# A change to a kernel

A Trainium2 kernel in raw Bass. Each change is traced through the code before it is run; then its result is given, and at the end why.

## The inputs

From the reference program:

~~~python
D_MODEL = 1024
BATCH = 1
SEQ = 512
DEPTH = 2
HEAD_DIM = 64
ROPE_THETA = 10000.0
RMS_EPS = 1e-6
Q_BLOCK = 128
NEG_INF = -1e30
FORCE = 1e30
POOL_WINDOWS = (2, 4, 8, 16)
POOL_GROUPS = len(POOL_WINDOWS)
POOL_GROUP_DIM = D_MODEL // 16
POOL_DIM = POOL_GROUPS * POOL_GROUP_DIM
POOL_MAXW = max(POOL_WINDOWS)
NSA_HEADS = D_MODEL // 128
NSA_KV_GROUPS = 2
NSA_HPG = NSA_HEADS // NSA_KV_GROUPS
NSA_DIM = NSA_HEADS * HEAD_DIM
NSA_KV_DIM = NSA_KV_GROUPS * HEAD_DIM
CMP_BLOCK = 32
CMP_STRIDE = 16
CMP_HIDDEN = 256
SEL_BLOCK = 64
SEL_COUNT = 16
WINDOW = 512
MOBA_HEADS = 4
MOBA_DIM = MOBA_HEADS * HEAD_DIM
MOBA_BLOCK = 256
MOBA_TOPK = 3
D_FF = ((8 * D_MODEL + 3 * 256 - 1) // (3 * 256)) * 256
IN_SIZES = (POOL_DIM, NSA_DIM, 6 * NSA_KV_DIM, 3 * NSA_HEADS, 3 * MOBA_DIM, 3 * D_MODEL)
IN_COLS = sum(IN_SIZES)
kernel_name = "hybrid_pool_nsa_moba_block"
_drawn_inputs = setup_inputs
def setup_inputs(seed: int = 0) -> dict:
    key = jax.random.key(seed)
    ks = jax.random.split(key, 20)
    f32 = jnp.float32
    def nrm(k, shape, s):
        return jax.random.normal(k, shape, f32) * s
    return {
        "x": nrm(ks[0], (BATCH, SEQ, D_MODEL), 1.0),
        "attn_norm": 1.0 + nrm(ks[1], (DEPTH, D_MODEL), 0.05),
        "w_in": nrm(ks[2], (DEPTH, D_MODEL, IN_COLS), D_MODEL ** -0.5),
        "b_in": nrm(ks[3], (DEPTH, IN_COLS), 0.02),
        "pool_w": nrm(ks[4], (DEPTH, POOL_GROUPS, POOL_GROUP_DIM, POOL_GROUP_DIM), POOL_GROUP_DIM ** -0.5),
        "pool_scale": 1.0 + nrm(ks[5], (DEPTH, POOL_DIM), 0.05),
        "cmp_pos": nrm(ks[6], (DEPTH, 2, CMP_BLOCK, HEAD_DIM), 0.1),
        "cmp_w1": nrm(ks[7], (DEPTH, 2, CMP_BLOCK * HEAD_DIM, CMP_HIDDEN), (CMP_BLOCK * HEAD_DIM) ** -0.5),
        "cmp_b1": nrm(ks[8], (DEPTH, 2, CMP_HIDDEN), 0.02),
        "cmp_w2": nrm(ks[9], (DEPTH, 2, CMP_HIDDEN, HEAD_DIM), CMP_HIDDEN ** -0.5),
        "cmp_b2": nrm(ks[10], (DEPTH, 2, HEAD_DIM), 0.02),
        "w_br_pool": nrm(ks[11], (DEPTH, POOL_DIM, D_MODEL), POOL_DIM ** -0.5),
        "w_br_nsa": nrm(ks[12], (DEPTH, NSA_DIM, D_MODEL), NSA_DIM ** -0.5),
        "w_br_moba": nrm(ks[13], (DEPTH, MOBA_DIM, D_MODEL), MOBA_DIM ** -0.5),
        "w_out": nrm(ks[14], (DEPTH, D_MODEL, D_MODEL), D_MODEL ** -0.5),
        "ffn_norm": 1.0 + nrm(ks[15], (DEPTH, D_MODEL), 0.05),
        "w_gate": nrm(ks[16], (DEPTH, D_MODEL, D_FF), D_MODEL ** -0.5),
        "w_up": nrm(ks[17], (DEPTH, D_MODEL, D_FF), D_MODEL ** -0.5),
        "w_down": nrm(ks[18], (DEPTH, D_FF, D_MODEL), D_FF ** -0.5),
        "final_norm": 1.0 + nrm(ks[19], (D_MODEL,), 0.05),
    }
def setup_inputs(seed=0):
    import zlib
    import numpy as np
    out = dict(_drawn_inputs(seed))
    spreads = {}
    factors = {'cmp_pos': 2.688, 'cmp_b1': 8.0, 'cmp_b2': 7.329}
    for name, (base, spread) in spreads.items():
        noise = np.random.default_rng([zlib.crc32(name.encode()), seed]).standard_normal(out[name].shape)
        drawn = base * np.exp(spread * noise) if base else spread * noise
        out[name] = __import__('jax').numpy.asarray(drawn.astype(out[name].dtype))
    for name, factor in factors.items():
        out[name] = (out[name] * factor).astype(out[name].dtype)
    return out
~~~

## The kernel

This version passes the check below. Parts that the changes do not touch are left out, as marked.

~~~python
from contextlib import ExitStack
import concourse.bass as bass
from concourse import mybir
ALU = mybir.AluOpType
ACT = mybir.ActivationFunctionType
AX = mybir.AxisListType
F32 = mybir.dt.float32
F32R = mybir.dt.float32r
BF16 = mybir.dt.bfloat16
ds = bass.ds
P = 128
D = 1024
S = 512
LAYERS = 2
DK = D // P
QT = S // P
HD = 64
FF = 2816
FT = FF // P
EPS = 1e-6
NEG = -1e30
QSCALE = HD ** -0.5
# ... lines 23 to 28 left out
RING = 4
C_F1, C_MIX, C_AT, C_BR, C_OUT, C_GU, C_DN, NCH = 0, 18, 30, 50, 58, 66, 110, 132
MIX = "GkkkkGvGvvvG"
MIX_G = MIX.count("G")
# ... lines 33 to 38 left out
VTILES = [c for c, t in enumerate(F1) if t[1] == "v"]
NG_COL, NG, GT_W = 1536, 24, 32
BG_COL = 2328
# ... lines 42 to 48 stand in the diff
    at = {}
    def place(name, shape, dt, offset):
        at[name] = offset
        return nc.alloc_sbuf_tensor_at(name, shape, dt, offset=base + offset)
    x = place("x", [P, DK, S], F32, 0)
    h_hi = place("h_hi", [P, DK, S], F32R, 16 * KB)
    h_lo = place("h_lo", [P, DK, S], F32R, 32 * KB)
# ... lines 56 to 60 left out
    act_hi = place("act_hi", [P, FT, S], F32R, 80 * KB)
    act_lo = place("act_lo", [P, FT, S], F32R, 124 * KB)
    gates = place("gates", [P, 24, S], F32, 80 * KB)
# ... lines 64 to 69 stand in the diff
    cmp_blo = place("cmp_blo", [P, 2, 16, 2 * NCMP], F32R, 112 * KB)
    cmp_bhi = place("cmp_bhi", [P, 2, 16, 2 * NCMP], F32R, 120 * KB)
# ... lines 72 to 77 left out
    probs = place("probs", [P, 2, S], F32, 156 * KB)
# ... lines 79 to 104 left out
    rstd = place("rstd", [P, S], F32, 184 * KB)
    ssq = place("ssq", [P, S], F32, 186 * KB)
    tmp = place("tmp", [P, 2, S], F32, 188 * KB)
    kon = place("kon", [P, NK], F32, 192 * KB)
    o = 192 * KB + 4 * 1576
    vec = place("vec", [P, NV], F32, o); o += 4 * 168
    sw = place("sw", [P, NSW], F32, o); o += 4 * NSW
    ng_hi = place("ng_hi", [P, DK * NG], F32R, o); o += 4 * 192
    ng_lo = place("ng_lo", [P, DK * NG], F32R, o); o += 4 * 192
    k16 = place("k16", [P, 2, P], BF16, o); o += 512
# ... lines 115 to 122 left out
    epsb = place("epsb", [P, 8], F32, o); o += 32
    fn = place("fn", [P, 8], F32, o); o += 32
    o_end = base + o
    ident = kon[:, K_ID:K_ID + P]
    ones = kon[:, K_ONE:K_ONE + P]
    cos = kon[:, K_COS:K_COS + S]
    sin = kon[:, K_SIN:K_SIN + S]
    cm_neg = kon[:, K_CM0:K_CM0 + QT * NC_PAD].rearrange("p (q n) -> p q n", q=QT)
    cm_one = kon[:, K_CM1:K_CM1 + QT * NC_PAD].rearrange("p (q n) -> p q n", q=QT)
    assert o_end <= nc.sbuf_usable_end, o_end - nc.sbuf_usable_end
    with ExitStack() as ctx:
        def sem(name):
# ... lines 135 to 144 stand in the diff
        w_used = sem("w_used")
        x_ready = sem("x_ready")
# ... lines 147 to 152 stand in the diff
        ng_done = sem("ng_done")
        lin_evac = sem("lin_evac")
# ... lines 155 to 210 left out
        gu_evac = sem("gu_evac")
# ... lines 212 to 218 left out
        pool_self = sem("pool_self")
        br_part = sem("br_part")
        eps_set = sem("eps_set")
# ... lines 222 to 224 left out
        class Chain:
            def __init__(self, eng, s, l, per_layer):
                self.eng, self.s, self.base, self.k, self.per = eng, s, l * per_layer, 0, per_layer
            def link(self, ins):
                ins.then_inc(self.s, 1)
                self.k += 1
                self.eng.wait_ge(self.s, self.base + self.k)
            def enter(self, i, n, step, first=0):
                self.outer = (self.base, self.k, n, step, first)
                self.base = self.base + i * step
                self.k -= first * step
            def leave(self):
                base, k, n, step, first = self.outer
                assert self.k - k == step - first * step, (self.s, self.k - k)
                self.base, self.k = base, k + n * step
            def end(self):
                assert self.k == self.per, (self.s, self.k)
        def flat_rows(dram, i):
            return dram[ds(i, 1)].rearrange("a p n -> p (a n)")
        def settle(eng):
            eng.sem_inc(passed, 1)
        def flat(ap):
            return ap.rearrange("p a s -> p (a s)")
# ... lines 248 to 261 stand in the diff
                            slot = (first + j) % RING
                            sp.wait_ge(w_used, NCH * l + RING * i + (first + j + 1))
                            sp.dma_start(w_raw[:, slot, :], flat_rows(weights, NCH * l + RING * i + (first + j))
                                         ).then_inc(raw_in[slot], 16)
                def stack_tokens(kv):
                    if kv == 0:
                        sp.wait_ge(roped, 11 * l + 1)
                    else:
                        sp.wait_ge(y_done, NLIN * l + 2)
                        sp.wait_ge(cb_ready, 2 * l + 1)
                    for g in range(2):
                        src = cmp_src[HD * g:HD * g + HD, kv, :]
                        sp.dma_start(cmp_x[0:HD, g, :], src).then_inc(cx_in, 16)
                        sp.dma_start(cmp_x[HD:P, g, 0:S - 1], src[:, 1:S]).then_inc(cx_in, 16)
                def load_one(c, i=None):
                    at_c = NCH * l + c if i is None else NCH * l + RING * i + c
                    sp.wait_ge(w_used, at_c + 1)
                    sp.dma_start(w_raw[:, c % RING, :], flat_rows(weights, at_c)).then_inc(raw_in[c % RING], 16)
                def stage(s, q_src, kv_tile, heads):
                    sp.dma_start(st_q[:, s, :], q_src).then_inc(staged[s], 16)
                    for half, g in enumerate(heads):
                        sp.dma_start(st_k[HD * half:HD * half + HD, s, :],
                                     ks[HD * g:HD * g + HD, kv_tile, :]).then_inc(staged[s], 16)
                        sp.dma_start(st_v[:, s, :, HD * half:HD * half + HD],
                                     vs[:, :, kv_tile, HD * g:HD * g + HD]).then_inc(staged[s], 16)
                def turn(i, q_srcs, kv_tiles, heads):
                    for j in range(RING):
                        load_one(C_AT + RING + j, i)
                        if j % 2:
# ... lines 291 to 297 stand in the diff
                stack_tokens(1)
                loads(20, 4)
                loads(24, 8)
                sp.wait_ge(roped, 11 * l + 11)
                sp.wait_ge(v_ready, 4 * l + 4)
# ... lines 303 to 306 left out
                for g, turns in ((0, (0, 1)), (1, (1, 3))):
                    with sp.Fori(*turns) as i:
# ... lines 309 to 313 left out
                loads(56, 76)
            for n in range(DK):
                sp.wait_ge(fin_done, n + 1)
                sp.dma_start(out[:, n, :], x[:, n, :]).then_inc(stored, 16)
            sp.wait_ge(stored, 16 * DK)
        @block.tensor
        def _(pe):
            pe.sem_inc(w_used, RING)
            pe.sem_inc(ms_done, 1)
# ... lines 323 to 329 stand in the diff
                return nc.tensor.matmul(dst, top, lo, start=False, stop=last, skip_group_check=skip)
            def column_tile(slot, dst, hi, lo, k0=0, k1=DK, each=None):
                for k in range(k0, k1):
                    if each is not None:
                        each(k)
# ... lines 335 to 343 stand in the diff
                    if n >= 2:
                        pe.wait_ge(v_ready, 4 * l + n - 1)
# ... lines 346 to 349 left out
                for c in range(18):
                    pe.wait_ge(w_ready, NCH * l + c + 1)
                    if c >= 4:
# ... lines 353 to 360 stand in the diff
                pe.wait_ge(lin_evac, NLIN * l + 15)
                for k in range(DK):
                    mm = split_product(bank[2][0:NG, :], ng_hi[:, k * NG:k * NG + NG], ng_lo[:, k * NG:k * NG + NG],
                                       h_hi[:, k, :], h_lo[:, k, :], k == 0, k == DK - 1)
                mm.then_inc(ng_done, 1)
                def hidden_chunk(c, kv, q):
                    pe.wait_ge(w_ready, NCH * l + c + 1)
# ... lines 368 to 374 left out
                    mm.then_inc(w_used, 1)
# ... lines 376 to 383 left out
                for m, kind in enumerate(MIX):
                    c = C_MIX + m
                    if kind == "G":
                        pe.wait_ge(w_ready, NCH * l + c + 1)
                        pe.wait_ge(lin_evac, NLIN * l + 19 + gate_n - 3)
                        column_tile(c % RING, bank[(19 + gate_n) % 4][:], h_hi, h_lo).then_inc(w_used, 1)
# ... lines 390 to 493 left out
                def gate_steps(i, t):
                    j, k0 = t // 4, 2 * (t % 4)
                    c = C_AT + j
                    if k0 == 0:
                        pe.wait_ge(w_ready, NCH * l + RING * i + (c + 1))
# ... lines 499 to 503 left out
                    if k0 == DK - 2:
                        mm.then_inc(w_used, 1)
# ... lines 506 to 530 left out
                for n in range(DK):
                    pe.wait_ge(w_ready, NCH * l + C_BR + n + 1)
                    if n >= 2:
                        pe.wait_ge(br_mul, 8 * l + n - 1)
                    each = (lambda k: pe.wait_ge(abc_ready, 8 * l + k + 1)) if n == 0 else None
# ... lines 536 to 538 left out
                    column_tile(slot, bank[b + 2][:], abc_hi, abc_lo, 6, 8, each).then_inc(w_used, 1)
                def out_products(n, k0, k1):
# ... lines 541 to 547 left out
                    if k1 == DK:
                        mm.then_inc(w_used, 1)
                for n in range(2):
                    pe.wait_ge(w_ready, NCH * l + C_OUT + n + 1)
                    out_products(n, 0, DK - 1)
                for n in range(2):
                    out_products(n, DK - 1, DK)
                for n in range(2, DK):
# ... lines 556 to 568 stand in the diff
                        mm = split_product(bank[n][:], w_top[:, slot, n * P:n * P + P],
                                           w_rem[:, slot, n * P:n * P + P], hi, lo, first, last)
                        if last and n < DK - 1:
                            mm.then_inc(dn_done, 1)
                    mm.then_inc(w_used, 1)
                def down_static(f):
                    pe.wait_ge(w_ready, NCH * l + C_DN + f + 1)
                    pe.wait_ge(f_ready, FT * l + f + 1)
                    down((C_DN + f) % RING, act_hi[:, f, :], act_lo[:, f, :], f == 0, f == FT - 1)
                down_static(0)
                down_static(1)
                with pe.Fori(0, 4) as i:
                    for j in range(4):
                        pe.wait_ge(w_ready, NCH * l + 4 * i + (C_DN + 2 + j + 1))
                        pe.wait_ge(f_ready, FT * l + 4 * i + (2 + j + 1))
                        down((C_DN + 2 + j) % RING, flat(act_hi[:, ds(4 * i + (2 + j), 1), :]),
# ... lines 585 to 604 stand in the diff
                        act.wait_ge(raw_in[slot], 16 * (NCH // RING) * l + 16 * (c // RING + 1))
                    else:
                        act.wait_ge(raw_in[slot], 16 * (NCH // RING) * l + 16 * i + 16 * (c // RING + 1))
                    nc.scalar.copy(w_top[:, slot, :], w_raw[:, slot, :]).then_inc(w_split_hi, 1)
                def norm_tile(k, norm):
                    act.wait_ge(x_ready, 16 * l + 8 * norm + k + 1)
                    if k >= 2:
                        act.wait_ge(h_ready, 16 * l + 8 * norm + k)
# ... lines 613 to 622 stand in the diff
                    act.wait_ge(cb_ready, 2 * l + kv + 1)
# ... lines 624 to 630 stand in the diff
                    if kind in ("kc", "k", "q"):
                        s = roped_n % 2
                        if roped_n >= 2:
                            act.wait_ge(roped, 11 * l + roped_n - 1)
                        if kind == "q":
                            if idx == 0:
                                act.wait_ge(qb_done, l + 1)
                            nc.scalar.activation(r_in[:, s, :], t_in, ACT.Identity, bias=qb[:, idx:idx + 1],
                                                 scale=QSCALE).then_inc(y_done, 1)
                        else:
                            nc.scalar.activation(r_in[:, s, :], t_in, ACT.Identity, bias=bias).then_inc(y_done, 1)
# ... lines 642 to 647 left out
                    elif kind == "vc":
                        nc.scalar.activation(cmp_src[:, 1, :], t_in, ACT.Identity, bias=bias).then_inc(y_done, 1)
                    elif kind == "v":
                        if idx >= 2:
                            act.wait_ge(vt_done, 4 * l + idx - 1)
                        nc.scalar.activation(vt[:, idx % 2, :], t_in, ACT.Identity, bias=bias).then_inc(y_done, 1)
                    else:
                        if idx == 1:
                            act.wait_ge(d_ready, 2 * l + 1)
                        nc.scalar.activation(pool_u[:, 16:16 + S], t_in, ACT.Identity, bias=bias).then_inc(y_done, 1)
# ... lines 658 to 664 left out
                for m, kind in enumerate(MIX):
                    prep(C_MIX + m + 2)
                    if m in (K_END + 1, V_END + 1):
                        kv = 0 if m == K_END + 1 else 1
                        act.wait_ge(gelu_t, 2 * l + kv + 1)
                        nc.scalar.activation(hid[0:2 * NCMP, 2, :], hid[0:2 * NCMP, 1, :], ACT.Tanh, scale=GELU_B).then_inc(gelu_a, 1)
                    if kind == "G":
                        act.wait_ge(lin_evac, NLIN * l + 19 + gate_n + 1)
                        nc.scalar.activation(gates[:, gate_n, :], tmp[:, (19 + gate_n) % 2, :], ACT.Tanh,
                                             bias=gb[:, gate_n + 1:gate_n + 2], scale=0.5).then_inc(y_done, 1)
# ... lines 675 to 677 left out
                    if m == 3:
                        for t in range(2):
                            act.wait_ge(py_done, 2 * l + 2)
                            nc.scalar.activation(a_out[:, t, :], bank[4 + t][:], ACT.Identity,
                                                 scale=vec[:, V_PS + t:V_PS + t + 1]).then_inc(a_ready, 1)
# ... lines 683 to 689 left out
                for pair in range(4):
                    ins = nc.scalar.copy(o_cmp[:, pair, :], bank[2 + pair][:])
                ins.then_inc(co_ready, 1)
                def exp_tile(i, t):
# ... lines 694 to 696 left out
                    nc.scalar.activation(probs[:, t % 2, 0:n], bank[t % 2][:, 0:n], ACT.Exp,
                                         bias=row_max[:, t % 2:t % 2 + 1],
                                         accum_out=row_sum[:, t // 4 % 4, 0, t % 4:t % 4 + 1]).then_inc(at_exp, 1)
                def turn(i, last):
                    for t in range(16):
# ... lines 702 to 715 left out
                        if t % 4 == 3:
                            act.wait_ge(lin_evac, NLIN * l + RING * i + (19 + MIX_G + j + 1))
                            nc.scalar.activation(flat(gates[:, ds(RING * i + (MIX_G + j), 1), :]),
                                                 tmp[:, (19 + MIX_G + j) % 2, :], ACT.Tanh,
                                                 bias=gb[:, ds(RING * i + (MIX_G + j + 1), 1)], scale=0.5
                                                 ).then_inc(y_done, 1)
                exp_tile(0, 0)
                with act.Fori(0, 4) as i:
# ... lines 724 to 729 left out
                def merged_hi(n):
                    act.wait_ge(br_sum, 8 * l + n + 1)
                    nc.scalar.activation(mg_hi[:, n, :], br_m[:, n % 2, :], ACT.Copy, scale=0.5).then_inc(br_hi, 1)
                for n in range(DK):
                    prep(C_BR + n + 2)
                    if n >= 1:
                        merged_hi(n - 1)
                merged_hi(DK - 1)
                for n in range(DK):
# ... lines 739 to 761 stand in the diff
            dve.sem_inc(h_ready, 1)
            dve.sem_inc(at_cd, 1)
            dve.sem_inc(at_o, 1)
            dve.sem_inc(at_scale, 2)
            dve.sem_inc(gu_evac, 4)
            nc.vector.memset(epsb[:], EPS).then_inc(eps_set, 1)
# ... lines 768 to 776 stand in the diff
                nc.vector.reciprocal(rstd[:], rstd[:]).then_inc(rstd_done, 1)
                dve.wait_ge(rstd_done, count)
# ... lines 779 to 785 stand in the diff
                    nc.vector.tensor_tensor(w_rem[:, slot, :], w_raw[:, slot, :], w_top[:, slot, :], ALU.subtract
                                            ).then_inc(w_ready, 1)
                def norm_tile(k, norm):
# ... lines 789 to 798 stand in the diff
                                        ).then_inc(gb_done, 1)
                dve.wait_ge(ng_w, l + 1)
                nc.vector.tensor_tensor(ng_lo[:], sw[:, W_NG:W_NG + DK * NG], ng_hi[:], ALU.subtract
# ... lines 802 to 811 left out
                def pool_difference(t):
                    dve.wait_ge(pool_sum, 2 * l + t + 1)
                    for half, total in ((0, pool_b), (1, pool_c)):
                        r = slice(HD * half, HD * half + HD)
                        order.link(nc.vector.tensor_tensor(
                            pool_d[r, t, 0:16], total[r, 16:32], kon[r, K_INV + 16 * t:K_INV + 16 * t + 16], ALU.mult))
                        nc.vector.tensor_tensor(pool_d[r, t, 0:16], pool_d[r, t, 0:16], pool_u[r, 16:32],
                                                ALU.subtract)
                        ins = nc.vector.scalar_tensor_tensor(
                            out=pool_d[r, t, 16:S], in0=total[r, 32:16 + S], scalar=kon[r, K_INVW + t:K_INVW + t + 1],
# ... lines 822 to 832 stand in the diff
                        blocks_rest(0)
                store_v(3)
# ... lines 835 to 837 left out
                nc.vector.tensor_tensor(tmp[0:NG, 0, :], bank[2][0:NG, :], rstd[0:NG, :], ALU.mult
                                        ).then_inc(lin_evac, 1)
                def gate_tile(n, i=None):
                    if i is None:
                        c, b = C_MIX + [m for m, kind in enumerate(MIX) if kind == "G"][n], (19 + n) % 4
                        dve.wait_ge(w_used, NCH * l + c + 1 + RING)
                        dve.wait_ge(y_done, NLIN * l + 19 + n - 1)
                    else:
                        j = n - MIX_G
                        b = 6 + j % 2
                        dve.wait_ge(w_used, NCH * l + RING * i + (C_AT + j + 1 + RING))
# ... lines 849 to 851 left out
                def gelu(kv):
                    c = C_MIX + (V_END if kv else K_END)
                    dve.wait_ge(w_used, NCH * l + c + 1 + RING)
# ... lines 855 to 872 left out
                for m, kind in enumerate(MIX):
# ... lines 874 to 876 left out
                    if m == 3:
                        dve.wait_ge(ngt_done, l + 1)
                        nc.vector.tensor_scalar(gt[:, :, 0:NG],
                                                bank[6][:, 0:QT * NG].rearrange("p (q g) -> p q g", q=QT), 0.5, 0.5,
                                                ALU.mult, ALU.add).then_inc(gt_ready, 1)
# ... lines 882 to 886 left out
                    if m == K_END + 2:
                        store_hidden(0)
                        dve.wait_ge(kc_done, l + 1)
                        nc.vector.tensor_scalar(kcmp[:, :, 0:NCMP],
                                                bank[4][:, 0:2 * NCMP].rearrange("p (g n) -> p g n", g=2),
                                                vec[:, V_CB2:V_CB2 + 1], None, ALU.add).then_inc(kc_ready, 1)
# ... lines 893 to 902 left out
                    if m == V_END:
                        dve.wait_ge(cs_exp, l + 1)
                        for qt in range(QT):
                            mask = cm_one[:, qt:qt + 1, :].to_broadcast([P, 8, NC_PAD])
                            ins = nc.vector.tensor_tensor(cmp_p[:, qt], cmp_p[:, qt], mask, ALU.mult)
# ... lines 908 to 920 left out
                for g in range(2):
                    for a in range(4):
                        r = slice(32 * a, 32 * a + NCMP)
                        ins = nc.vector.tensor_tensor(vcmp[r, g, HD * (a % 2):HD * (a % 2) + HD],
                                                      bank[6][r, g * HD:g * HD + HD], vec[r, V_CB2V:V_CB2V + HD],
                                                      ALU.add)
                ins.then_inc(vc_ready, 1)
# ... lines 928 to 932 left out
                def scale_head(i, h):
                    dve.wait_ge(at_pv, 80 * l + 16 * i + (4 * h + 4 + 2))
                    total, inverse, scale = (row_sum[:, h, k, :] for k in range(3))
# ... lines 936 to 940 left out
                    nc.vector.tensor_tensor(
                        o_row[:, h // 2, :, half:half + HD],
                        bank[4 + h % 2][:, 0:QT * HD].rearrange("p (q f) -> p q f", q=QT),
                        scale.unsqueeze(2).to_broadcast([P, QT, HD]), ALU.mult).then_inc(at_scale, 1)
                def turn(i, first, last):
                    for t in range(16):
# ... lines 947 to 962 left out
                        if t == 3 and not first:
# ... lines 964 to 968 left out
                            nc.vector.tensor_tensor(o, bank[5][:], o_c, ALU.add).then_inc(at_o, 1)
# ... lines 970 to 996 left out
                for n in range(DK):
                    prep(C_BR + n + 2)
                    dve.wait_ge(w_used, NCH * l + C_BR + n + 1 + RING)
                    if n >= 2:
                        dve.wait_ge(br_sum, 8 * l + n - 1)
                    for b in range(3):
                        ins = nc.vector.scalar_tensor_tensor(
                            out=br_t[:, 3 * (n % 2) + b, :], in0=gates[:, 8 * b + n, :], scalar=1.0,
                            in1=bank[3 * (n % 2) + b][:], op0=ALU.add, op1=ALU.mult)
                    ins.then_inc(br_mul, 1)
# ... lines 1007 to 1009 left out
                for n in range(DK):
                    prep(C_OUT + n + 2)
                    dve.wait_ge(w_used, NCH * l + C_OUT + n + 1 + RING)
                    nc.vector.tensor_tensor(x[:, n, :], bank[6 + n % 2][:], x[:, n, :], ALU.add).then_inc(x_ready, 1)
# ... lines 1014 to 1019 stand in the diff
                    nc.vector.tensor_tensor(flat(act_lo[:, ds(2 * i + s, 1), :]), f_a[:, s, :],
# ... lines 1021 to 1036 stand in the diff
                    else:
                        dve.wait_ge(w_used, NCH * l + NCH + RING)
                    nc.vector.tensor_tensor(x[:, n, :], bank[n][:], x[:, n, :], ALU.add).then_inc(x_ready, 1)
                order.end()
            reciprocal_root(2 * LAYERS + 1)
            for n in range(DK):
                nc.vector.scalar_tensor_tensor(out=x[:, n, :], in0=x[:, n, :], scalar=fn[:, n:n + 1], in1=rstd[:],
# ... lines 1044 to 1064 stand in the diff
                        src = cmp_x[:, :, 16 * b:16 * b + 16 * NCMP].rearrange("p g (n r) -> p r g n", r=16)[:, 0:16:2]
                        pos = vec[:, V_POS + 16 * kv + 8 * b:V_POS + 16 * kv + 8 * b + 8]
                        ins = nc.gpsimd.tensor_tensor(
                            cmp_b[:, kv, 8 * b:8 * b + 8, :].rearrange("p j (g n) -> p j g n", g=2), src,
                            pos.unsqueeze(2).unsqueeze(3).to_broadcast([P, 8, 2, NCMP]), ALU.add)
                    ins.then_inc(cb_ready, 1)
                rope_n = 0
                for c in range(18):
                    kind, idx = F1[c][1], F1[c][2]
                    if kind in ("kc", "k", "q"):
# ... lines 1075 to 1081 left out
                        nc.gpsimd.tensor_tensor(dst, r_m[:, 0, :], r_m[:, 1, :], ALU.add).then_inc(roped, 1)
# ... lines 1083 to 1085 left out
                    elif kind == "u":
                        if idx == 0:
                            for buf in (pool_u, pool_b, pool_c):
                                ins = nc.gpsimd.memset(buf[:, 0:16], 0.0)
                            order.link(ins)
                        pool.wait_ge(y_done, NLIN * l + c + 1)
                        def window(dst, src, shift):
                            return nc.gpsimd.tensor_tensor(dst[:, 16:16 + S], src[:, 16:16 + S],
                                                           src[:, 16 - shift:16 + S - shift], ALU.add)
                        order.link(window(pool_b, pool_u, 1))
                        if idx == 0:
                            window(pool_c, pool_b, 2).then_inc(pool_sum, 1)
                        else:
                            order.link(window(pool_c, pool_b, 2))
                            order.link(window(pool_b, pool_c, 4))
                            window(pool_c, pool_b, 8).then_inc(pool_sum, 1)
                blocks(1)
                for n in range(DK):
# ... lines 1104 to 1106 left out
                    pool_mul = nc.gpsimd.tensor_tensor(br_m[:, n % 2, :], br_t[:, 3 * (n % 2), :],
                                                       br_t[:, 3 * (n % 2) + 1, :], ALU.add)
                    pool_mul.then_inc(br_part, 1)
# ... lines 1110 to 1116 stand in the diff
                        pool.wait_ge(gu_evac, 44 * l + 4 * i + (2 * s + 2 + 4))
# ... lines 1118 to 1124 stand in the diff
def layout(np, a):
    mixed_gates = [C_MIX + m for m, kind in enumerate(MIX) if kind == "G"]
    hidden_chunks = [C_MIX + m for m, kind in enumerate(MIX) if kind != "G"]
    weights = np.empty((LAYERS * NCH, P, CH), np.float32)
    vectors = np.zeros((LAYERS, P, NV), np.float32)
    small = np.zeros((LAYERS, P, NSW), np.float32)
    hidden_bias = np.zeros((LAYERS, P, 512), np.float32)
    for l in range(LAYERS):
        w = weights[l * NCH:(l + 1) * NCH]
# ... lines 1134 to 1171 left out
def constants(np):
# ... lines 1173 to 1189 left out
    causal = np.where(np.arange(P)[None, :] > np.arange(P)[:, None], NEG, 0.0).astype(np.float32)
    return k, causal
def kernel(**inputs):
# ... lines 1193 to 1196 left out
    weights, vectors, small, hidden_bias = layout(np, a)
    consts, causal = constants(np)
# ... lines 1199 to 1211 left out
~~~

## The check

Each version is built for the chip and then run in the instruction-level simulator with its race detector on. The run must end, and the outputs must be finite and agree with the reference within bounds. A version can fail by a data race, a semaphore race, a deadlock, NaN or inf, wrong values, a read of memory that it has not written, or a refusal by the build. The simulator fills memory that was never written with NaN and refuses most reads of bytes that still belong to an earlier tile. The race detector takes semaphore waits and drains, with what follows from them, as order. Queue order serves between TensorE's matmuls and transposes, except in the row-tile case below; on another engine it does not order a compute instruction's write after an earlier compute instruction's read, whatever the distance. It also counts as data races, when nothing orders them, two engines on one PSUM bank and 32-partition quadrant, reads included; two matmuls from different row tiles of one tiling mode into one bank and quadrant; and two Pool instructions in which different Q7 cores both read or both write the same 16 partitions, the cores being counted from each operand's start partition. A wait on an engine's compute instruction covers its earlier compute instructions. Most reads of SBUF or PSUM bytes last written under another tensor's name are refused, padding included.

## Change 1, to the kernel above

~~~diff
--- before.py
+++ after.py
@@ -42,7 +42,8 @@
 V_AN, V_B1N, V_BNG, V_BG, V_PS, V_FN, V_CB2, V_POS, V_CB2V, NV = 0, 8, 26, 27, 51, 53, 61, 62, 94, 158
 W_NG, W_2K, W_2V, W_PW, NSW = 0, 192, 448, 576, 832
 K_ID, K_ONE, K_COS, K_SIN, K_CM0, K_CM1, K_INV, K_INVW, NK = 0, 128, 256, 768, 1280, 1408, 1536, 1568, 1570
-DVE_LINKS, POOL_LINKS = 58, 34
+POOL_SQ = 6
+DVE_LINKS, POOL_LINKS = 58, 30
 def trunk(nc, xT, weights, vectors, small, hidden_bias, consts, causal, final_norm, out):
     KB = 1024
     base = 16640
@@ -64,6 +65,7 @@
     mg_hi = place("mg_hi", [P, DK, S], F32R, 80 * KB)
     mg_lo = place("mg_lo", [P, DK, S], F32R, 96 * KB)
     sq = place("sq", [P, S], F32, 112 * KB)
+    sq_a = place("sq_a", [P, 2, S], F32, 114 * KB)
     cmp_src = place("cmp_src", [P, 2, S], F32, 104 * KB)
     cmp_x = place("cmp_x", [P, 2, S], F32, 108 * KB)
     cmp_b = place("cmp_b", [P, 2, 16, 2 * NCMP], F32, 112 * KB)
@@ -135,10 +137,13 @@
             return ctx.enter_context(nc.semaphore(name))
         bank = [ctx.enter_context(nc.psum_tensor(f"bank{b}", [P, S], F32)) for b in range(8)]
         const_in = sem("const_in")
+        x_first = sem("x_first")
+        x_rest = sem("x_rest")
         bias_in = sem("bias_in")
         ht_done = sem("ht_done")
         ht_ready = sem("ht_ready")
         small_in = sem("small_in")
+        sw_in = sem("sw_in")
         raw_in = [sem(f"raw_in{s}") for s in range(RING)]
         w_split_hi = sem("w_split_hi")
         w_ready = sem("w_ready")
@@ -147,6 +152,9 @@
         xg_done = sem("xg_done")
         h_ready = sem("h_ready")
         ssq_ready = sem("ssq_ready")
+        sq_act = sem("sq_act")
+        sq_sum = sem("sq_sum")
+        sq_used = sem("sq_used")
         ms_done = sem("ms_done")
         std_done = sem("std_done")
         rstd_done = sem("rstd_done")
@@ -248,14 +256,10 @@
         block = ctx.enter_context(nc.Block())
         @block.sync
         def _(sp):
-            sp.dma_start(x[:], xT).then_inc(const_in, 16)
-            sp.dma_start(kon[:], consts).then_inc(const_in, 16)
-            sp.dma_start(tmp[:, 0, 0:P], causal).then_inc(const_in, 16)
-            sp.dma_start(fn[:], final_norm).then_inc(const_in, 16)
+            sp.dma_start(x[:, 0:2, :], xT[:, 0:2, :]).then_inc(x_first, 16)
             with sp.Fori(0, LAYERS) as l:
                 sp.wait_ge(h_ready, 16 * l + 1)
                 sp.dma_start(vec[:], flat_rows(vectors, l)).then_inc(small_in, 16)
-                sp.dma_start(sw[:], flat_rows(small, l)).then_inc(small_in, 16)
                 def loads(first, n):
                     with sp.Fori(0, n // RING) as i:
                         for j in range(RING):
@@ -291,7 +295,9 @@
                             s = j // 2
                             sp.wait_ge(at_pv, 80 * l + 16 * i + (8 * s + 8 + 2))
                             stage(s, q_srcs[s], kv_tiles[s], heads)
-                loads(0, 16)
+                loads(0, 4)
+                sp.dma_start(sw[:], flat_rows(small, l)).then_inc(sw_in, 16)
+                loads(4, 12)
                 sp.dma_start(flat(cb1[:]), flat_rows(hidden_bias, l)).then_inc(bias_in, 16)
                 stack_tokens(0)
                 loads(16, 4)
@@ -323,7 +329,7 @@
             pe.sem_inc(at_pv, 2)
             pe.sem_inc(at_t, 2)
             pe.wait_ge(eps_set, 6)
-            pe.wait_ge(const_in, 64)
+            pe.wait_ge(const_in, 48)
             def split_product(dst, top, rem, hi, lo, first, last, skip=False):
                 nc.tensor.matmul(dst, top, hi, start=first, stop=False, skip_group_check=skip)
                 nc.tensor.matmul(dst, rem, hi, start=False, stop=False, skip_group_check=skip)
@@ -335,9 +341,11 @@
                     mm = split_product(dst, w_top[:, slot, k * P:k * P + P], w_rem[:, slot, k * P:k * P + P],
                                        hi[:, k, :], lo[:, k, :], k == k0, k == k1 - 1)
                 return mm
-            def sum_squares(count):
-                pe.wait_ge(ssq_ready, count)
-                nc.tensor.matmul(bank[7][:], ones, ssq[:], start=True, stop=True).then_inc(ms_done, 1)
+            def sum_squares(norm):
+                pe.wait_ge(ssq_ready, POOL_SQ * norm + POOL_SQ)
+                nc.tensor.matmul(bank[7][:], ones, ssq[:], start=True, stop=False)
+                pe.wait_ge(sq_sum, norm + 1)
+                nc.tensor.matmul(bank[7][:], ones, sq_a[:, 0, :], start=False, stop=True).then_inc(ms_done, 1)
             with pe.Fori(0, LAYERS) as l:
                 def turn_v(n):
                     pe.wait_ge(y_done, NLIN * l + VTILES[n] + 1)
@@ -353,8 +361,8 @@
                         pe.wait_ge(lin_evac, NLIN * l + c - 3)
                     each = (lambda k: pe.wait_ge(h_ready, 16 * l + k + 2)) if c == 0 else None
                     column_tile(c % RING, bank[c % 4][:], h_hi, h_lo, each=each).then_inc(w_used, 1)
-                    if c == 0:
-                        sum_squares(16 * l + 8)
+                    if c == 2:
+                        sum_squares(2 * l)
                     if c - 2 in VTILES:
                         turn_v(VTILES.index(c - 2))
                 pe.wait_ge(ng_split, l + 1)
@@ -556,13 +564,17 @@
                     pe.wait_ge(w_ready, NCH * l + C_OUT + n + 1)
                     pe.wait_ge(x_ready, 16 * l + 8 + n - 1)
                     out_products(n, 0, DK)
-                pe.wait_ge(h_ready, 16 * l + 17)
-                sum_squares(16 * l + 16)
-                with pe.Fori(0, FT // 2) as i:
+                def gate_up(i, j, each=None):
+                    pe.wait_ge(w_ready, NCH * l + 4 * i + (C_GU + j + 1))
+                    pe.wait_ge(gu_evac, 44 * l + 4 * i + (j + 1))
+                    column_tile((C_GU + j) % RING, bank[j][:], h_hi, h_lo, each=each).then_inc(w_used, 1)
+                for j in range(4):
+                    gate_up(0, j, (lambda k: pe.wait_ge(h_ready, 16 * l + 8 + k + 2)) if j == 0 else None)
+                    if j == 0:
+                        sum_squares(2 * l + 1)
+                with pe.Fori(1, FT // 2) as i:
                     for j in range(4):
-                        pe.wait_ge(w_ready, NCH * l + 4 * i + (C_GU + j + 1))
-                        pe.wait_ge(gu_evac, 44 * l + 4 * i + (j + 1))
-                        column_tile((C_GU + j) % RING, bank[j][:], h_hi, h_lo).then_inc(w_used, 1)
+                        gate_up(i, j)
                 pe.wait_ge(gu_evac, 44 * l + 48)
                 def down(slot, hi, lo, first, last):
                     for n in range(DK):
@@ -585,20 +597,27 @@
                              flat(act_lo[:, ds(4 * i + (2 + j), 1), :]), False, False)
                 for f in range(18, FT):
                     down_static(f)
-            sum_squares(16 * LAYERS + 8)
+            for k in range(DK):
+                pe.wait_ge(sq_act, 4 * LAYERS + k + 1)
+                ins = nc.tensor.matmul(bank[0][:], ones, sq_a[:, k % 2, :], start=k == 0, stop=k == DK - 1)
+                ins.then_inc(ms_done if k == DK - 1 else sq_used, 1)
         @block.scalar
         def _(act):
             act.sem_inc(at_exp, 2)
             act.sem_inc(at_ca, 1)
-            act.wait_ge(const_in, 64)
+            act.dma_start(probs[:, 0, 0:P], causal).then_inc(const_in, 16)
+            act.dma_start(kon[:], consts).then_inc(const_in, 16)
+            act.dma_start(fn[:], final_norm).then_inc(const_in, 16)
+            act.dma_start(x[:, 2:DK, :], xT[:, 2:DK, :]).then_inc(x_rest, 16)
             act.wait_ge(eps_set, 6)
-            def root(count):
+            act.wait_ge(x_first, 16)
+            def root(count, b=7):
                 act.wait_ge(ms_done, count)
-                nc.scalar.activation(rstd[:], bank[7][:], ACT.Sqrt, bias=epsb[:, 0:1], scale=1.0 / D
+                nc.scalar.activation(rstd[:], bank[b][:], ACT.Sqrt, bias=epsb[:, 0:1], scale=1.0 / D
                                      ).then_inc(std_done, 1)
             with act.Fori(0, LAYERS) as l:
                 act_order = Chain(act, act_chain, l, 16)
-                act.wait_ge(small_in, 32 * l + 32)
+                act.wait_ge(small_in, 16 * l + 16)
                 def prep(c, i=None):
                     slot = c % RING
                     if i is None:
@@ -613,10 +632,21 @@
                     g = vec[:, (V_FN if norm else V_AN) + k:(V_FN if norm else V_AN) + k + 1]
                     act_order.link(nc.scalar.activation(tmp[:, k % 2, :], x[:, k, :], ACT.Identity, scale=g))
                     nc.scalar.copy(h_hi[:, k, :], tmp[:, k % 2, :]).then_inc(xg_done, 1)
+                def squares(norm):
+                    act.wait_ge(ms_done, norm + 1)
+                    for k in range(POOL_SQ, DK):
+                        act.wait_ge(x_ready, 8 * norm + k + 1)
+                        nc.scalar.activation(sq_a[:, k - POOL_SQ, :], x[:, k, :], ACT.Square).then_inc(sq_act, 1)
                 prep(0)
                 for k in range(DK):
+                    if k == 2:
+                        act.wait_ge(x_rest, 16)
                     norm_tile(k, 0)
                 prep(1)
+                squares(2 * l)
+                prep(2)
+                prep(3)
+                act.wait_ge(sw_in, 16 * l + 16)
                 nc.scalar.copy(ng_hi[:], sw[:, W_NG:W_NG + DK * NG]).then_inc(ng_w, 1)
                 root(2 * l + 2)
                 def blocks_hi(kv):
@@ -624,7 +654,8 @@
                     nc.scalar.copy(cmp_bhi[:, kv], cmp_b[:, kv]).then_inc(cb_hi, 1)
                 roped_n = 0
                 for c in range(18):
-                    prep(c + 2)
+                    if 1 <= c < 17:
+                        prep(c + 3)
                     kind, idx = F1[c][1], F1[c][2]
                     t_in, bias = tmp[:, c % 2, :], vec[:, V_B1N + c:V_B1N + c + 1]
                     act.wait_ge(lin_evac, NLIN * l + c + 1)
@@ -739,23 +770,34 @@
                     prep(C_OUT + n + 2)
                     norm_tile(n, 1)
                 act_order.end()
+                squares(2 * l + 1)
+                prep(C_GU + 2)
                 root(2 * l + 3)
                 def ffn_hi(i, s):
                     act.wait_ge(fa_ready, FT * l + 2 * i + (s + 1))
                     nc.scalar.copy(flat(act_hi[:, ds(2 * i + s, 1), :]), f_a[:, s, :]).then_inc(fa_hi, 1)
                 with act.Fori(0, FT // 2) as i:
                     for j in range(4):
-                        prep(C_GU + j + 2, i)
+                        prep(C_GU + j + 3, i)
                         if j % 2 == 0:
                             act.wait_ge(gu_evac, 44 * l + 4 * i + (4 + j + 1))
                             nc.scalar.activation(f_s[:, j // 2, :], f_g[:, j // 2, :], ACT.Silu
                                                  ).then_inc(silu_done, 1)
                         else:
                             ffn_hi(i, j // 2)
-                with act.Fori(0, 5) as i:
+                with act.Fori(0, 4) as i:
                     for j in range(4):
-                        prep(C_DN + 2 + j, i)
-            root(2 * LAYERS + 2)
+                        prep(C_DN + 3 + j, i)
+                for f in range(19, FT):
+                    prep(C_DN + f)
+            for k in range(DK):
+                act.wait_ge(x_ready, 16 * LAYERS + k + 1)
+                if k >= 2:
+                    act.wait_ge(sq_used, k - 1)
+                else:
+                    act.wait_ge(ms_done, 2 * LAYERS + 1)
+                nc.scalar.activation(sq_a[:, k % 2, :], x[:, k, :], ACT.Square).then_inc(sq_act, 1)
+            root(2 * LAYERS + 2, 0)
         @block.vector
         def _(dve):
             dve.sem_inc(x_ready, DK)
@@ -768,9 +810,9 @@
             nc.vector.memset(kcmp[:], 0.0).then_inc(eps_set, 1)
             nc.vector.memset(vcmp[:], 0.0).then_inc(eps_set, 1)
             nc.vector.memset(gt[:], 1.0).then_inc(eps_set, 1)
-            dve.wait_ge(const_in, 64)
+            dve.wait_ge(const_in, 48)
             nc.vector.tensor_copy(k16[:, 0, :], ident).then_inc(eps_set, 1)
-            nc.vector.tensor_copy(k16[:, 1, :], tmp[:, 0, 0:P]).then_inc(eps_set, 1)
+            nc.vector.tensor_copy(k16[:, 1, :], probs[:, 0, 0:P]).then_inc(eps_set, 1)
             dve.wait_ge(eps_set, 6)
             def reciprocal_root(count):
                 dve.wait_ge(std_done, count)
@@ -779,7 +821,7 @@
                 settle(dve)
             with dve.Fori(0, LAYERS) as l:
                 order = Chain(dve, dve_chain, l, DVE_LINKS)
-                dve.wait_ge(small_in, 32 * l + 32)
+                dve.wait_ge(small_in, 16 * l + 16)
                 def prep(c, i=None):
                     slot = c % RING
                     dve.wait_ge(w_split_hi, NCH * l + (c + 1) if i is None else NCH * l + 4 * i + (c + 1))
@@ -789,10 +831,16 @@
                     dve.wait_ge(xg_done, 16 * l + 8 * norm + k + 1)
                     nc.vector.tensor_tensor(h_lo[:, k, :], tmp[:, k % 2, :], h_hi[:, k, :], ALU.subtract
                                             ).then_inc(h_ready, 1)
+                def squares(norm):
+                    dve.wait_ge(sq_act, 2 * norm + 2)
+                    nc.vector.tensor_tensor(sq_a[:, 0, :], sq_a[:, 0, :], sq_a[:, 1, :], ALU.add).then_inc(sq_sum, 1)
                 prep(0)
                 for k in range(DK):
                     norm_tile(k, 0)
                 prep(1)
+                squares(2 * l)
+                prep(2)
+                prep(3)
                 nc.vector.tensor_scalar(qb[:, 0:6], vec[:, V_B1N + 6:V_B1N + 12], QSCALE, None, ALU.mult
                                         ).then_inc(qb_done, 1)
                 nc.vector.tensor_scalar(gb[:, 0:25], vec[:, V_BNG:V_BNG + 25], 0.5, None, ALU.mult
@@ -822,11 +870,12 @@
                             in1=pool_u[r, 32:16 + S], op0=ALU.mult, op1=ALU.subtract)
                     ins.then_inc(d_ready, 1)
                 for c in range(18):
-                    prep(c + 2)
                     dve.wait_ge(w_used, NCH * l + c + 1 + RING)
                     if c >= 2:
                         dve.wait_ge(y_done, NLIN * l + c - 1)
                     nc.vector.tensor_tensor(tmp[:, c % 2, :], bank[c % 4][:], rstd[:], ALU.mult).then_inc(lin_evac, 1)
+                    if 1 <= c < 17:
+                        prep(c + 3)
                     if c >= 15:
                         store_v(c - 15)
                     if c == 17:
@@ -1014,6 +1063,8 @@
                     if n >= 1:
                         norm_tile(n - 1, 1)
                 norm_tile(DK - 1, 1)
+                squares(2 * l + 1)
+                prep(C_GU + 2)
                 reciprocal_root(2 * l + 2)
                 def ffn_rest(i, s):
                     dve.wait_ge(fa_hi, FT * l + 2 * i + (s + 1))
@@ -1021,16 +1072,18 @@
                                             flat(act_hi[:, ds(2 * i + s, 1), :]), ALU.subtract).then_inc(f_ready, 1)
                 with dve.Fori(0, FT // 2) as i:
                     for j in range(4):
-                        prep(C_GU + j + 2, i)
                         dve.wait_ge(w_used, NCH * l + 4 * i + (C_GU + j + 1 + RING))
                         nc.vector.tensor_tensor((f_u if j % 2 else f_g)[:, j // 2, :], bank[j][:], rstd[:], ALU.mult
                                                 ).then_inc(gu_evac, 1)
+                        prep(C_GU + j + 3, i)
                         if j == 2:
                             ffn_rest(i, 0)
                     ffn_rest(i, 1)
-                with dve.Fori(0, 5) as i:
+                with dve.Fori(0, 4) as i:
                     for j in range(4):
-                        prep(C_DN + 2 + j, i)
+                        prep(C_DN + 3 + j, i)
+                for f in range(19, FT):
+                    prep(C_DN + f)
                 for n in range(DK):
                     if n < DK - 1:
                         dve.wait_ge(dn_done, 7 * l + n + 1)
@@ -1044,21 +1097,23 @@
                                                op0=ALU.mult, op1=ALU.mult).then_inc(fin_done, 1)
         @block.gpsimd
         def _(pool):
-            pool.wait_ge(const_in, 64)
-            def squares(order, readers, xr):
-                pool.wait_ge(ms_done, readers)
+            pool.wait_ge(const_in, 48)
+            pool.wait_ge(x_first, 16)
+            pool.wait_ge(x_rest, 16)
+            def squares(order, norm):
+                pool.wait_ge(ms_done, norm + 1)
                 settle(pool)
                 order.link(nc.gpsimd.memset(ssq[:], 0.0))
-                for k in range(DK):
-                    pool.wait_ge(x_ready, xr + k + 1)
+                for k in range(POOL_SQ):
+                    pool.wait_ge(x_ready, 8 * norm + k + 1)
                     order.link(nc.gpsimd.tensor_tensor(sq[:], x[:, k, :], x[:, k, :], ALU.mult))
                     nc.gpsimd.tensor_tensor(ssq[:], ssq[:], sq[:], ALU.add).then_inc(ssq_ready, 1)
-                    pool.wait_ge(ssq_ready, xr + k + 1)
+                    pool.wait_ge(ssq_ready, POOL_SQ * norm + k + 1)
                     settle(pool)
             with pool.Fori(0, LAYERS) as l:
                 order = Chain(pool, pool_self, l, POOL_LINKS)
-                squares(order, 2 * l + 1, 16 * l)
-                pool.wait_ge(small_in, 32 * l + 32)
+                squares(order, 2 * l)
+                pool.wait_ge(small_in, 16 * l + 16)
                 def blocks(kv):
                     pool.wait_ge(cx_in, 128 * l + 64 * kv + 64)
                     for b in range(2):
@@ -1110,7 +1165,7 @@
                     pool.wait_ge(br_part, 8 * l + n + 1)
                     nc.gpsimd.tensor_tensor(br_m[:, n % 2, :], br_m[:, n % 2, :], br_t[:, 3 * (n % 2) + 2, :],
                                             ALU.add).then_inc(br_sum, 1)
-                squares(order, 2 * l + 2, 16 * l + 8)
+                squares(order, 2 * l + 1)
                 with pool.Fori(0, FT // 2) as i:
                     for s in range(2):
                         pool.wait_ge(silu_done, FT * l + 2 * i + (s + 1))
@@ -1118,7 +1173,6 @@
                         nc.gpsimd.tensor_tensor(f_a[:, s, :], f_s[:, s, :], f_u[:, s, :], ALU.mult
                                                 ).then_inc(fa_ready, 1)
                 order.end()
-            squares(Chain(pool, pool_self, LAYERS, POOL_LINKS), 2 * LAYERS + 1, 16 * LAYERS)
 def tiles_by_k(w):
     k = w.shape[0] // P
     return w.reshape(k, P, -1).transpose(1, 0, 2).reshape(P, -1)
~~~

### Trace

1. The diff, in order.
   - Constants: POOL_SQ = 6, POOL_LINKS 34 to 30. New `sq_a` at 114 KB, 4 KB. New semaphores x_first, x_rest, sw_in, sq_act, sq_sum, sq_used.
   - SP: loads only x[:, 0:2]; `sw` moves after loads(0, 4) onto sw_in; loads(0, 16) is split.
   - PE: const_in 48; sum_squares adds a second matmul from sq_a, called after c == 2 and after gate_up(0, 0); the first gate/up trip is peeled; the last norm accumulates eight matmuls in bank[0].
   - ACT: issues causal (now into probs), kon, fn and the rest of x; adds squares(); prep runs one chunk further ahead.
   - DVE: adds squares(), moves evacuations before prep, copies the mask from probs. Pool: six squares per norm; the final call is removed.

2. Start-up. const_in gets 3 × 16 = 48, and every waiter asks for 48, the full total. ACT issues its DMAs before `act.wait_ge(eps_set, 6)`; DVE supplies the sixth eps_set after const_in 48, so no cycle forms. DVE reads `probs[:, 0, 0:P]` under the name the DMA wrote. ACT writes probs only after eps_set 6. The placements in lines 79 to 104 are left out; kcmp, vcmp and gt are memset by the same DVE early on and are used around the same attention as probs. Nothing printed puts them on 156 KB.

3. Who reads x before it lands? ACT waits x_first, then x_rest at k == 2. Pool waits both. DVE first touches x in the out update, long after its xg_done waits on ACT work that followed x_rest. Closed by `act.wait_ge(x_rest, 16)`.

4. small_in now counts vec alone: 16·l + 16, two layers, 16 and 32. `sw` is read by ACT after `sw_in`, and by DVE after `ng_w`, which ACT raises after that wait. PE passes ng_split before MIX. Does the layer 1 write of sw hit late layer 0 readers? SP has waited w_used up to NCH + 4; with the initial 4 that means all 132 tiles of layer 0. Ordered.

5. Bytes of sq_a, 114 to 118 KB: among these are act_hi and gates tiles 17 and 18, and part of cmp_b and cmp_blo (7936 bytes each from 112 KB if NCMP is 31). mg_lo ends at 112 KB, sq at 114 KB.
   - Norm 0: the next writer is Pool's cmp_b, behind cx_in, behind roped, y_done, lin_evac, rstd, ms_done. The PE read precedes it.
   - Norm 1: ACT waits x_ready 16l + 15. DVE's reads of gates 17 and 18 are earlier than the DVE instruction that raises it.
   - Norm 2: x_ready 23 comes from the DVE update n = 6 after dn_done 7, raised by the f = 21 matmul. The reads of act_hi[17] and [18] are earlier on PE.
   - Final: x_ready 33 needs dn_done 8, also from f = 21. Same result.

6. sq_a counts. Norm n: ACT raises sq_act to 2n + 2; DVE waits 2n + 2, adds in place, sq_sum = n + 1; PE waits n + 1. Reuse waits ms_done n + 1, initial 1 plus n matmuls. Final: PE waits 8 + k + 1. ACT at k = 0, 1 waits ms_done 5; at k = 2 it waits sq_used 1, matmul 0 done; at k = 7, sq_used 6, matmul 5 done. The k = 7 matmul makes ms_done 6, which root(6, 0) wants, and std_done 5 feeds reciprocal_root(5).

7. Pool. Links per norm 1 + 6 = 7, before 9; 34 − 4 = 30, so the assertion holds. ssq_ready ends at 6n + 6, PE's wait. The memset of ssq waits ms_done n + 1, the previous reader.

8. Banks. Bank 7 at norm 1: was DVE's read for n = 7 done? The old `pe.wait_ge(h_ready, 16 * l + 17)` is gone, but `each` at k = 7 waits 16l + 8 + 9 = 16l + 17. gate_up(0, 0) enters bank 0 after h_ready 16l + 10, which DVE raises after all its branch reads. At c == 2 all eight h tiles of the norm have been awaited. Bank 0 at the end: DVE's read raises x_ready 33, ACT squares, PE waits sq_act 9. No collision.

9. Lin preps. Before: 2..19. Now 2, 3 at the head, then c = 1..16 gives 4..19; MIX begins at 20. prep(4) at c = 1 needs tile 0 consumed. PE tile 4 wants w_ready 5 and lin_evac 1. At c = 16, prep(19) needs tile 15. The F1 table is not shown; if v tiles are 12 to 15, DVE's store_v(0) now follows prep(18), which needs ACT past c = 14, hence vt_done 1 from turn_v(0) at PE c = 14. PE turn_v(2) at c = 16 then gets v_ready 1. No circle.
   An early DVE evac c = 0 writes tmp[0]; ACT's reads of it are behind xg_done, and tile 0's w_used covers h_ready. The ng evacuation into tmp has its waits in left-out lines 835 to 837, so it stays an open dependence: prep(19) no longer follows ACT's c = 16 read.

10. FFN preps. OUT reaches 67, then C_GU + 2 = 68; i = 0 gives 69..72, i = 10 gives 109..112; then 113..128 from four trips, then 129, 130, 131. Each chunk once. Is f_g protected now that the evacuation precedes prep? At i = 1, j = 0 DVE has passed w_split_hi for chunk 72, which ACT issued at i = 0, j = 3, after both Silus. f_u[0] and f_u[1] are released through fa_ready, fa_hi and ffn_rest. Trip 0: PE j = 3 needs chunk 69, prepared after evac 0; ACT prep(72) needs tile 68. DVE prep(71) needs ACT past ffn_hi(0, 0), which needs gu_evac 6, already raised. It moves.

11. Order at the FFN join: PE stops in sum_squares for ssq_ready and sq_sum; ACT's squares need x_ready and ms_done 2l + 2, DVE's need sq_act. prep(68) waits tile 64, an out tile finished before gate_up. No dependence on the blocked PE.

12. Legality: Square on ACT from SBUF to SBUF, a DVE add, fp32 matmuls with fp32 operands, 512 columns in one bank, start on the first only. Nothing else writes bank 7 between the two halves.

13. Weighing: every count and alias on printed lines closes. The riskiest new access is sq_a over act_hi and gates, closed by `act.wait_ge(x_ready, 8 * norm + k + 1)`. The residual risk is the unseen wait before the ng write to tmp. The forecast is a pass.

Verdict before the run: it passes the check (chance of passing: 85 in 100).

### Result

The version passed the check.

## Why change 1 passed

A near version failed with a data race:

~~~text
PsumBankConflict: PSUM bank conflict (core 0): DVE READ(bank7) and the earlier PE WRITE(bank7) both use PSUM bank 7, partitions 0-31, and nothing orders them: the earlier instruction is PE instruction #7578 and engine DVE is only synchronized with PE instructions through #7576.
Prior Instruction I-4048 :  PE Matmult wait:S[sq_act]>=10 out=[dt.float32@bank7_set:[[512, 128], [1, 512]]] in=[dt.float32@sq_a_63_set+512:[[1024, 128], [1, 512]], dt.float32@kon_103_set+128:[[1570, 128], [1, 128]]] start_tensor_calc=False stop_tensor_calc=False tile_size=(128, 128) tile_position=(0, 0)  update:S[sq_used]++1
[cut]
~~~

From that version to this one:

~~~diff
--- before.py
+++ after.py
@@ -600,5 +600,5 @@
             for k in range(DK):
                 pe.wait_ge(sq_act, 4 * LAYERS + k + 1)
-                ins = nc.tensor.matmul(bank[7][:], ones, sq_a[:, k % 2, :], start=k == 0, stop=k == DK - 1)
+                ins = nc.tensor.matmul(bank[0][:], ones, sq_a[:, k % 2, :], start=k == 0, stop=k == DK - 1)
                 ins.then_inc(ms_done if k == DK - 1 else sq_used, 1)
         @block.scalar
@@ -612,7 +612,7 @@
             act.wait_ge(eps_set, 6)
             act.wait_ge(x_first, 16)
-            def root(count):
+            def root(count, b=7):
                 act.wait_ge(ms_done, count)
-                nc.scalar.activation(rstd[:], bank[7][:], ACT.Sqrt, bias=epsb[:, 0:1], scale=1.0 / D
+                nc.scalar.activation(rstd[:], bank[b][:], ACT.Sqrt, bias=epsb[:, 0:1], scale=1.0 / D
                                      ).then_inc(std_done, 1)
             with act.Fori(0, LAYERS) as l:
@@ -798,5 +798,5 @@
                     act.wait_ge(ms_done, 2 * LAYERS + 1)
                 nc.scalar.activation(sq_a[:, k % 2, :], x[:, k, :], ACT.Square).then_inc(sq_act, 1)
-            root(2 * LAYERS + 2)
+            root(2 * LAYERS + 2, 0)
         @block.vector
         def _(dve):
~~~

The easiest place to break is the closing norm. PE starts its eight sums at `pe.wait_ge(sq_act, 4 * LAYERS + k + 1)`, 9 for k = 0. ACT raises that after x_ready 33: the initial 8, 16 from layer 0, 8 from layer 1's out updates and one down update. At that point DVE is known only to have read `bank[0]`; its reads of `bank[1]` to `bank[7]` may still be pending. `nc.tensor.matmul(bank[0][:], ones, ...)` writes the one bank whose read raised 33, and `root(2 * LAYERS + 2, 0)` reads the sum there once ms_done is 6.

The near version wrote `bank[7]`. Its message names the k = 1 matmul (`wait:S[sq_act]>=10`, updating sq_used) against a DVE read of bank 7, likely the n = 7 down update. DVE knows PE only through #7576, likely the last down matmul behind `dve.wait_ge(w_used, NCH * l + NCH + RING)`, while the sum is #7578.

The deciding rule, that two engines on one bank and quadrant need an order, stands in the message. The Trainium skill's PSUM page has it too, as a real collision on trn2.

The trace in hindsight. Step 8 decided it: "Bank 0 at the end: DVE's read raises x_ready 33, ACT squares, PE waits sq_act 9" is the order the near version lacked. Step 13 ranked `sq_a` over act_hi and gates as riskiest, while the near run broke at the bank.

Step 2's placement of kcmp, vcmp and gt rested on left-out lines, and step 9 took the v tiles as 12 to 15. Step 9 also left open whether the ng write to tmp is ordered after ACT's c = 16 read, its waits being left out. The pass settles these for the simulator's check; a chip was not run.

To carry over. When a new matmul group starts while another engine is still emptying PSUM banks one by one, find which bank's read raised the semaphore value the matmul waits for, and check that the group writes only a bank already read by then.
